# A change to a kernel

A Trainium2 kernel in Tile. Each change is traced through the code before it is run; then its result is given, and at the end why.

## The inputs

From the reference program:

~~~python
D_MODEL = 2048
BATCH = 1
SEQ = 256
DEPTH = 1
GRID_W = 64
HEAD_DIM = 128
N_HEADS = D_MODEL // HEAD_DIM
N_HEADS_NA = N_HEADS // 4
N_HEADS_DIL = N_HEADS - N_HEADS_NA
W_NA = N_HEADS_NA * HEAD_DIM
W_DIL = N_HEADS_DIL * HEAD_DIM
NA_ROWS = 8
NA_COLS = 16
NA_QCOLS = 16
NA_KCOLS = NA_QCOLS + NA_COLS
DIL_PAIRS = ((128, 1), (512, 4), (2048, 16))
D_FF = 5632
PLE_DIM = 256
ROPE_THETA = 10000.0
EPS = 1e-6
NEG = -1e30
kernel_name = "hymba_style_na_dilated_macaron_encoder"
_drawn_inputs = setup_inputs
def setup_inputs(seed: int = 0) -> dict:
    key = jax.random.key(seed)
    ks = jax.random.split(key, 24)
    D = D_MODEL
    f32 = jnp.float32
    def nrm(k, shape, scale):
        return jax.random.normal(k, shape, f32) * scale
    def gain(k):
        return 1.0 + 0.05 * jax.random.normal(k, (DEPTH, D), f32)
    return {
        "x": nrm(ks[0], (BATCH, SEQ, D), 1.0),
        "p": nrm(ks[1], (DEPTH, BATCH, SEQ, PLE_DIM), 1.0),
        "ffn1_pre_g": gain(ks[2]),
        "ffn1_w_gate": nrm(ks[3], (DEPTH, D, D_FF), D ** -0.5),
        "ffn1_w_up": nrm(ks[4], (DEPTH, D, D_FF), D ** -0.5),
        "ffn1_w_down": nrm(ks[5], (DEPTH, D_FF, D), D_FF ** -0.5),
        "ffn1_post_g": gain(ks[6]),
        "mix_pre_g": gain(ks[7]),
        "w_qkv": nrm(ks[8], (DEPTH, D, 3 * D), D ** -0.5),
        "na_rpb": nrm(ks[9], (DEPTH, N_HEADS_NA, 2 * NA_ROWS - 1, 2 * NA_COLS - 1), 0.1),
        "out_g": gain(ks[10]),
        "w_o": nrm(ks[11], (DEPTH, D, D), D ** -0.5),
        "mix_post_g": gain(ks[12]),
        "ffn2_pre_g": gain(ks[13]),
        "ffn2_w_gate": nrm(ks[14], (DEPTH, D, D_FF), D ** -0.5),
        "ffn2_w_up": nrm(ks[15], (DEPTH, D, D_FF), D ** -0.5),
        "ffn2_w_down": nrm(ks[16], (DEPTH, D_FF, D), D_FF ** -0.5),
        "ffn2_post_g": gain(ks[17]),
        "ple_pre_g": gain(ks[18]),
        "w_ple_gate": nrm(ks[19], (DEPTH, D, D), D ** -0.5),
        "w_ple_proj": nrm(ks[20], (DEPTH, PLE_DIM, D), PLE_DIM ** -0.5),
        "ple_post_g": gain(ks[21]),
    }
def setup_inputs(seed=0):
    import zlib
    import numpy as np
    out = dict(_drawn_inputs(seed))
    spreads = {}
    factors = {'ffn2_pre_g': 2.84, 'ffn2_post_g': 4.12, 'ple_pre_g': 18.896, 'ple_post_g': 3.03}
    for name, (base, spread) in spreads.items():
        noise = np.random.default_rng([zlib.crc32(name.encode()), seed]).standard_normal(out[name].shape)
        drawn = base * np.exp(spread * noise) if base else spread * noise
        out[name] = __import__('jax').numpy.asarray(drawn.astype(out[name].dtype))
    for name, factor in factors.items():
        out[name] = (out[name] * factor).astype(out[name].dtype)
    return out
~~~

## The kernel

This version passes the check below.

~~~python
from contextlib import ExitStack
import concourse.bass as bass
import concourse.tile as tile
from concourse import mybir
from concourse.masks import make_identity
from concourse._compat import with_exitstack
F32 = mybir.dt.float32
F32R = mybir.dt.float32r
AF = mybir.ActivationFunctionType
ALU = mybir.AluOpType
AX = mybir.AxisListType
PSUM = bass.MemoryType.PSUM
P = 128
D = 2048
S = 256
NT = S // P
DFF = 5632
PLE = 256
HD = 128
GW = 64
NB = 512
KB = NB // P
EPS = 1e-6
SUPER = 8
MID = 3
BIG = 3.0e38
@with_exitstack
def encoder_layer(ctx: ExitStack, tc: tile.TileContext, a: dict, out: bass.AP):
    nc = tc.nc
    const = ctx.enter_context(tc.tile_pool(name="const", bufs=1))
    resid = ctx.enter_context(tc.tile_pool(name="resid", bufs=1))
    acts = ctx.enter_context(tc.tile_pool(name="acts", bufs=1))
    wpool = ctx.enter_context(tc.tile_pool(name="wpool", bufs=3))
    work = ctx.enter_context(tc.tile_pool(name="work", bufs=2))
    small = ctx.enter_context(tc.tile_pool(name="small", bufs=4))
    ps_acc = ctx.enter_context(tc.tile_pool(name="ps_acc", bufs=4, space=PSUM))
    ps_tr = ctx.enter_context(tc.tile_pool(name="ps_tr", bufs=2, space=PSUM))
    ps_o = ctx.enter_context(tc.tile_pool(name="ps_o", bufs=2, space=PSUM))
    ident = const.tile([P, P], F32, name="ident")
    make_identity(nc, ident)
    mhalf = const.tile([P, 16], F32, name="mhalf")
    nc.gpsimd.memset(mhalf, -0.5)
    nc.scalar.activation(mhalf[:, 15:], mhalf[:, :1], AF.Copy, scale=mhalf[:, :1])
    def load_rows(w, r0, n, c0, pool=wpool, bufs=3):
        raw = pool.tile([P, 4, NB], F32, name="raw", bufs=bufs)
        rows_ = w[r0 : r0 + n * P, c0 : c0 + NB]
        raw_loads.append(nc.sync.dma_start(raw[:, :n], rows_.rearrange("(k p) n -> p k n", p=P)))
        return raw
    def split(raw):
        n = raw.shape[1]
        wh = wpool.tile([P, 2, NB], F32R, name="wh", bufs=6)
        wl = wpool.tile([P, 2, NB], F32R, name="wl", bufs=6)
        splits[:] = [
            nc.scalar.copy(wh[:, :n], raw),
            nc.vector.tensor_tensor(wl[:, :n], raw, wh[:, :n].bitcast(F32), op=ALU.subtract),
        ]
        return [(wh[:, i], wl[:, i]) for i in range(n)]
    def load_parts(w, r0, nk, c0):
        parts = []
        for k0 in range(0, nk, 4):
            n = min(4, nk - k0)
            raw = load_rows(w, r0 + k0 * P, n, c0)
            for j in range(0, n, 2):
                parts += split(raw[:, j : min(j + 2, n)])
        return parts
    def mac(acc, xs, parts, first=False, last=False, low_last=False):
        if low_last:
            for i, ((xh, xl), (wh, wl)) in enumerate(zip(xs, parts)):
                nc.tensor.matmul(acc, xh, wh, start=first and i == 0, stop=False)
                nc.tensor.matmul(acc, xh, wl, start=False, stop=False)
            for i, ((xh, xl), (wh, wl)) in enumerate(zip(xs, parts)):
                nc.tensor.matmul(acc, xl, wh, start=False, stop=last and i == len(parts) - 1)
            return
        for i, ((xh, xl), (wh, wl)) in enumerate(zip(xs, parts)):
            lead, tail = first and i == 0, last and i == len(parts) - 1
            nc.tensor.matmul(acc, xh, wh, start=lead, stop=False, skip_group_check=True)
            nc.tensor.matmul(acc, xl, wh, start=False, stop=False, skip_group_check=True)
            nc.tensor.matmul(acc, xh, wl, start=False, stop=tail, skip_group_check=True)
    def of_tile(lhs, t):
        tok = slice(t * P, (t + 1) * P)
        return [(hi[:, tok], lo[:, tok]) for hi, lo in lhs]
    later, raw_loads, splits, ffn_pool, sums_pool = [], [], [], [None], [None]
    def product(
        acc, lhs, w, r0, c0, first=True, last=True, steps=None, ahead=None, mid=None, jobs=True, low_last=False
    ):
        nk = len(lhs)
        s0 = 0
        for n in steps or [nk % SUPER] * (nk % SUPER > 0) + [SUPER] * (nk // SUPER):
            if ahead is not None:
                ahead(s0)
            parts = load_parts(w, r0 + s0 * P, n, c0)
            for t in range(NT):
                xs = of_tile(lhs[s0 : s0 + n], t)
                lead, tail = first and s0 == 0, last and s0 + n == nk
                cut = n - MID if mid is not None and t == NT - 1 and s0 + n == nk else 0
                if cut > 0:
                    mac(acc[t], xs[:cut], parts[:cut], first=lead)
                    lead = False
                if mid is not None and t == NT - 1 and s0 + n == nk:
                    mid()
                cut = max(cut, 0)
                mac(acc[t], xs[cut:], parts[cut:], first=lead, last=tail, low_last=low_last)
            s0 += n
            if jobs:
                run_later()
    def halves(lhs, a_, b_):
        n = len(lhs) // 2
        for r0 in (0, n):
            for acc, w, c0 in (a_, b_):
                product(
                    acc, lhs[r0 : r0 + n], w, r0 * P, c0, first=r0 == 0, last=r0 > 0, steps=[KB, KB],
                    low_last=True,
                )
    def run_later():
        for job in later:
            job()
        later.clear()
    def pair_product(lhs, sums, wa, ca, wb, cb, fill):
        k1, k2 = slice(0, KB), slice(KB, 2 * KB)
        a11, a12, a22 = of_tile(lhs[k1], 0), of_tile(lhs[k2], 0), of_tile(lhs[k2], 1)
        s1, s2, s3, s4 = sums
        def bank(name):
            return ps_acc.tile([P, NB], F32, name=f"pair_{name}", tag="acc")
        def kept(name, x):
            t = ffn_pool[0].tile([P, NB], F32, name=name, tag="part", bufs=4)
            nc.scalar.copy(t, x)
            return t
        def blocks(w, k, c):
            raw = ffn_pool[0].tile([P, KB, NB], F32, name="raw_b", bufs=4)
            rows_ = w[k * P : (k + KB) * P, c : c + NB]
            raw_loads.append(nc.sync.dma_start(raw, rows_.rearrange("(k p) n -> p k n", p=P)))
            return raw
        def split4(raw):
            return split(raw[:, :2]) + split(raw[:, 2:])
        def add(out_, x, y, op=ALU.add):
            nc.vector.tensor_tensor(out_, x, y, op=op)
        def rest(w, k, c, accs_, last=False):
            parts = load_parts(w, k * P, KB, c)
            for t, acc, lead in accs_:
                mac(acc, of_tile(lhs[k : k + KB], t), parts, first=lead, last=last)
        ra1, rb1 = blocks(wa, 0, ca), blocks(wb, 0, cb)
        rb2 = blocks(wb, KB, cb)
        g1, u0 = bank("g1"), bank("u0")
        mac(g1, a11, split4(ra1), first=True, last=True)
        g0_ = kept("g0_s", g1)
        add(ra1, ra1, rb1)
        mac(u0, s1, split4(ra1), first=True, last=True)
        u1_ = kept("u1_s", u0)
        run_later()
        add(ra1, ra1, rb2)
        mac(g1, s2, split4(ra1), last=True)
        u0_ = kept("u0_s", g1)
        fill()
        u1 = bank("u1")
        rest(wb, 2 * KB, cb, [(1, u1, True), (0, u0, False)])
        mac(u0, s4, split4(rb2))
        add(rb2, rb1, rb2)
        ra2 = blocks(wa, KB, ca)
        fill()
        rest(wb, 3 * KB, cb, [(1, u1, False), (0, u0, False)], last=True)
        add(u0_, u0, u0_, ALU.subtract)
        mac(g1, s3, split4(rb2), last=True)
        add(u1_, u1_, g1, ALU.subtract)
        add(u1_, u1, u1_)
        fill()
        g0 = bank("g0")
        mac(g0, a12, split4(ra2), first=True)
        add(ra1, ra1, ra2)
        mac(g1, a22, split4(ra1))
        fill()
        for k in (2 * KB, 3 * KB):
            rest(wa, k, ca, [(0, g0, False), (1, g1, False)], last=k == 3 * KB)
        assert len(lhs) == 4 * KB
        add(g0_, g0, g0_)
        return (g0_, g1), (u0_, u1_)
    def accs(name):
        return [ps_acc.tile([P, NB], F32, name=f"{name}{t}", tag="acc") for t in range(NT)]
    def gain(pool, g, c0, name, tag, bufs):
        t = pool.tile([P, NB], F32, name=name, tag=tag, bufs=bufs)
        nc.sync.dma_start(t, bass.AP(tensor=g.tensor, offset=g.offset + c0, ap=[[0, P], [1, NB]]))
        return t
    def rsqrt_mean(v, n, scale):
        m = small.tile([P, 1], F32, name="m")
        r = small.tile([P, 1], F32, name="r", bufs=30)
        c = scale * scale
        nc.vector.tensor_reduce(m, v, axis=AX.X, op=ALU.add)
        nc.vector.tensor_scalar(m, m, c / n, c * EPS, op0=ALU.mult, op1=ALU.add)
        nc.gpsimd.tensor_tensor(r, m, mhalf[:, :1], op=ALU.pow)
        return r
    def squares(x, acc_col):
        sq = work.tile([P, NB], F32, name="sq", tag="sq")
        nc.scalar.activation(sq, x, AF.Square, accum_out=acc_col)
    def transposed_split(x, hi, lo, t, g=None, pool=work, tag="sq", bufs=2):
        tr = ps_tr.tile([P, KB, P], F32, name="tr", tag="tr")
        for k in range(KB):
            nc.tensor.transpose(tr[:, k], x[:, k * P : (k + 1) * P], ident)
        tok = slice(t * P, (t + 1) * P)
        if g is not None:
            y = pool.tile([P, KB, P], F32, name="y_g", tag=tag, bufs=bufs)
            nc.vector.tensor_tensor(y, tr, g.unsqueeze(2).broadcast_to([P, KB, P]), op=ALU.mult)
            tr = y
        nc.scalar.copy(hi[:, :, tok], tr)
        nc.vector.tensor_tensor(lo[:, :, tok], tr, hi[:, :, tok].bitcast(F32), op=ALU.subtract)
        return tr
    def token_sums(*parts):
        n_all = sum(p_[0].shape[1] for p_ in parts)
        hi, lo = (
            sums_pool[0].tile([P, 2, 2, n_all, P], F32R, name=f"sums_{x}", tag=f"sums_{x}", bufs=1) for x in "hl"
        )
        k0 = 0
        for a11, a12, a21, a22 in parts:
            n = a11.shape[1]
            y = [work.tile([P, 2, 2, P], F32, name="y_s", tag="sq")[:, :, :n] for _ in range(2)]
            nc.vector.tensor_tensor(y[0][:, 0], a21, a22, op=ALU.subtract)
            nc.vector.tensor_tensor(y[0][:, 1], y[0][:, 0], a11, op=ALU.subtract)
            nc.vector.tensor_tensor(y[1][:, 0], a11, a21, op=ALU.subtract)
            nc.vector.tensor_tensor(y[1][:, 1], a12, y[0][:, 1], op=ALU.add)
            for i in range(2):
                hi_, lo_ = (x[:, i, :, k0 : k0 + n] for x in (hi, lo))
                nc.scalar.copy(hi_, y[i])
                nc.vector.tensor_tensor(lo_, y[i], hi_.bitcast(F32), op=ALU.subtract)
            k0 += n
        return [
            [(hi[:, i, j, k], lo[:, i, j, k]) for k in range(n_all)]
            for i in range(2)
            for j in range(2)
        ]
    def new_split(pool, name, bufs):
        hi = pool.tile([P, KB, S], F32R, name=f"{name}_h", tag=f"{name}_h", bufs=bufs)
        lo = pool.tile([P, KB, S], F32R, name=f"{name}_l", tag=f"{name}_l", bufs=bufs)
        return hi, lo
    def rows(blocks):
        return [(hi[:, k], lo[:, k]) for hi, lo in blocks for k in range(KB)]
    h = resid.tile([P, NT, D], F32, name="h")
    row_g = const.tile([P, 5, D // P], F32, name="row_g")
    nc.sync.dma_start(row_g, a["row_gT"].rearrange("p (i k) -> p i k", i=5))
    xT = a["xT"].rearrange("(k p) s -> p k s", p=P)
    x_blocks = [new_split(acts, "u", D // NB) for _ in range(D // NB)]
    x_first = []
    def load_x(k):
        if k % 2:
            return
        hi, lo = (u[:, k % KB : k % KB + 2] for u in x_blocks[k // KB])
        if k < 2 * KB:
            xb = ffn_pool[0].tile([P, 2, S], F32, name="xb", tag="part", bufs=4)
        else:
            xb = ffn_pool[0].tile([P, 2, S], F32, name="xb", tag="gs", bufs=2)
        nc.sync.dma_start(xb, xT[:, k : k + 2])
        for i in range(2):
            g = row_g[:, 0, k + i : k + i + 1]
            nc.scalar.activation(hi[:, i], xb[:, i], AF.Copy, scale=g)
            nc.vector.scalar_tensor_tensor(
                lo[:, i], xb[:, i], g, hi[:, i].bitcast(F32), op0=ALU.mult, op1=ALU.subtract
            )
        if k < 2 * KB:
            x_first.append(xb)
    def load_h(k):
        t = k // KB - 1
        if not 0 <= t < NT:
            return
        with tc.issue_after(raw_loads[-1].ins):
            nc.sync.dma_start(h[:, t], a["x"][t * P : (t + 1) * P])
    def prenorm_factor(t):
        ss = small.tile([P, D // NB], F32, name="ssh")
        for b in range(D // NB):
            squares(h[:, t, b * NB : (b + 1) * NB], ss[:, b : b + 1])
        return rsqrt_mean(ss, D, 1.0)
    last_f = {}
    def residual(fg, ssf, scale, blocks, rs, g, sums=None, y_pool=None):
        blocks += [new_split(acts, "u", D // NB) for _ in range(D // NB)]
        r, y0 = [], []
        for b0 in range(0, D // NB, 2):
            for t in range(NT):
                if b0 == 0:
                    r.append(rsqrt_mean(ssf[t], D, scale))
                for b in range(b0, b0 + 2):
                    cols = slice(b * NB, (b + 1) * NB)
                    fg_t = last_f.pop(t) if b == D // NB - 1 and t in last_f else fg[:, t, cols]
                    nc.vector.scalar_tensor_tensor(
                        h[:, t, cols], fg_t, r[t], h[:, t, cols], op0=ALU.mult, op1=ALU.add
                    )
                    y = transposed_split(
                        h[:, t, cols], *blocks[b], t, g[:, b * KB : (b + 1) * KB],
                        **(dict(pool=y_pool, tag="y0", bufs=4) if b < 2 and y_pool is not None else {}),
                    )
                    if b < 2:
                        y0.append(y)
                yield
        if sums is not None:
            later.append(
                lambda: sums.extend(token_sums(*([y[:, i : i + 2] for y in y0] for i in (0, 2))))
            )
        later.append(lambda: rs.extend(prenorm_factor(t) for t in range(NT)))
    def square_sums():
        return [small.tile([P, D // NB], F32, name="ssf") for _ in range(NT)]
    def swiglu(pool, f, ssf, res, blocks, rs, sums, w_gate, w_up, w_down, g_post):
        lhs = rows(blocks)
        ffn_pool[0] = pool
        f0 = 0
        def gated(x, t):
            y = pool.tile([P, NB], F32, name="gs", bufs=2)
            nc.scalar.activation(y, x, AF.Silu, scale=rs[t])
            return y
        def down_out(nb, b, t, acc, gp=None):
            f_t = f[:, t, b * NB : (b + 1) * NB]
            if nb == 0:
                nc.scalar.copy(f_t, acc)
            else:
                nc.vector.tensor_tensor(f_t, f_t, acc, op=ALU.add)
            if gp is not None:
                squares(f_t, ssf[t][:, b : b + 1])
                fg = f_t
                if b == D // NB - 1:
                    fg = last_f[t] = pool.tile([P, NB], F32, name="fg", tag="gs", bufs=2)
                nc.vector.tensor_tensor(fg, f_t, gp, op=ALU.mult)
        def down(nb, b, hid):
            acc = [ps_o.tile([P, NB], F32, name=f"down{t}", tag="o") for t in range(NT)]
            parts = load_parts(w_down, nb * NB, KB, b * NB)
            for t in range(NT):
                mac(acc[t], of_tile(rows([hid]), t), parts, first=True, last=True)
                down_out(nb, b, t, acc[t])
        nbs, waiting = DFF // NB, []
        def fill():
            if waiting and (job := waiting.pop(0)) is not None:
                job()
        for nb in range(nbs):
            c0 = nb * NB
            if True:
                if nb > 0:
                    gate, up = pair_product(lhs, sums, w_gate, c0, w_up, c0, fill)
                    gs = [gated(gate[t], t) for t in range(NT)]
                else:
                    gate, up = accs("gate"), accs("up")
                    if rs is None:
                        steps = [1, 1, 2, 4, 4, 4]
                        def ahead_gate(k):
                            for j in range(k, k + (4 if k >= KB else 1)):
                                load_x(j)
                        def ahead_up(k):
                            load_h(k)
                            if k == KB:
                                with tc.issue_after(splits[0].ins), tc.issue_after(splits[1].ins):
                                    for i, x in enumerate(x_first):
                                        g = row_g[:, 0, 2 * i : 2 * i + 2].unsqueeze(2).broadcast_to([P, 2, S])
                                        nc.vector.tensor_tensor(x, x, g, op=ALU.mult)
                                    half = [slice(t * P, (t + 1) * P) for t in range(NT)]
                                    sums[:] = token_sums(
                                        *([x[:, :, h_] for h_ in half for x in x_first[i::2]] for i in (0, 1))
                                    )
                        product(gate, lhs, w_gate, 0, c0, steps=steps, ahead=ahead_gate)
                        product(up, lhs, w_up, 0, c0, steps=[4] * 4, ahead=ahead_up)
                        rs = [prenorm_factor(t) for t in range(NT)]
                        gs = [gated(gate[t], t) for t in range(NT)]
                    else:
                        halves(lhs, (gate, w_gate, c0), (up, w_up, c0))
                        gs = [gated(gate[t], t) for t in range(NT)]
                hid = new_split(pool, "hid", 2)
                for t in range(NT):
                    y = up[t] if nb > 0 else pool.tile([P, NB], F32, name="hm", tag="part", bufs=4)
                    nc.vector.scalar_tensor_tensor(y, up[t], rs[t], gs[t], op0=ALU.mult, op1=ALU.mult)
                    later.append(lambda y=y, s_=hid, t=t: transposed_split(y, *s_, t))
            if nb < nbs - 1:
                waiting = [lambda b=b, nb=nb, h_=hid: down(nb, b, h_) for b in range(D // NB)]
                if nb == nbs - 2:
                    waiting[1:1], waiting[3:3] = [None], [None]
        for job in waiting:
            job()
        run_later()
        for b in range(D // NB):
            gp = gain(pool, g_post, b * NB, "g_post", "part", 4)
            acc = accs("down")
            def mid():
                down_out(nb, b, 0, acc[0], gp)
                if b == D // NB - 1:
                    next(res)
            product(acc, rows([hid]), w_down, nb * NB, b * NB, mid=mid)
            down_out(nb, b, 1, acc[1], gp)
    with tc.tile_pool(name="ffn1", bufs=2) as pool:
        f = pool.tile([P, NT, D], F32, name="f", bufs=1)
        sums_pool[0] = pool
        ssf, u_blocks, u_rs = square_sums(), [], []
        res = residual(f, ssf, 2.0, u_blocks, u_rs, row_g[:, 1])
        swiglu(
            pool, f, ssf, res, x_blocks, None, [],
            a["ffn1_w_gate"], a["ffn1_w_up"], a["ffn1_w_down"], a["ffn1_post_g"],
        )
        list(res)
    rs = u_rs
    mix = ctx.enter_context(ExitStack())
    pool = mix.enter_context(tc.tile_pool(name="mix", bufs=1))
    with ExitStack() as att:
        mconst = att.enter_context(tc.tile_pool(name="mconst", bufs=1))
        attn = att.enter_context(tc.tile_pool(name="attn", bufs=1))
        dil_bias = mconst.tile([P, NT, S], F32, name="dil_bias")
        nc.sync.dma_start(dil_bias, a["dil_bias"].rearrange("(t p) k -> p t k", p=P))
        na_mask = attn.tile([P, NT, S], F32, name="na_mask", tag="y", bufs=2)
        nc.sync.dma_start(na_mask, a["na_mask"].rearrange("(t p) k -> p t k", p=P))
        na_bias = [
            pool.tile([P, KB, S], F32, name="na_bias", tag=f"hid_{x}", bufs=4) for x in "hl"
        ]
        for t in range(NT):
            nc.sync.dma_start(na_bias[t], a["na_bias"][t * P : (t + 1) * P].rearrange("p (h k) -> p h k", h=KB))
            mask = na_mask[:, t].unsqueeze(1).broadcast_to([P, KB, S])
            nc.vector.tensor_tensor(na_bias[t], na_bias[t], mask, op=ALU.add)
        rope = mconst.tile([P, NT, 2, HD], F32, name="rope")
        nc.sync.dma_start(rope, a["rope"].rearrange("(t p) c d -> p t c d", p=P))
        lhs = rows(u_blocks)
        rq = []
        def query_factor():
            for t in range(NT):
                r = small.tile([P, 1], F32, name="rq", bufs=2)
                nc.vector.tensor_scalar(r, rs[t], HD**-0.5, 0.0, op0=ALU.mult, op1=ALU.add)
                rq.append(r)
        later.append(query_factor)
        def heads_transposed(acc, fac, rotate, name):
            hi, lo = (attn.tile([P, KB, S], F32R, name=f"{name}_{x}") for x in "hl")
            def turn(y, t):
                tr = ps_tr.tile([P, KB, P], F32, name="tr", tag="tr")
                for k in range(KB):
                    nc.tensor.transpose(tr[:, k], y[:, k].rearrange("p a d -> p (a d)"), ident)
                tok = slice(t * P, (t + 1) * P)
                nc.scalar.copy(hi[:, :, tok], tr)
                nc.vector.tensor_tensor(lo[:, :, tok], tr, hi[:, :, tok].bitcast(F32), op=ALU.subtract)
            for t in range(NT):
                y = attn.tile([P, KB, 2, HD // 2], F32, name="y", tag="y", bufs=2)
                src = acc[t].rearrange("p (h a d) -> p h a d", a=2, d=HD // 2)
                if rotate:
                    z = work.tile([P, KB, 2, HD // 2], F32, name="z", tag="sq")
                    cos = rope[:, t, 0].unsqueeze(1).broadcast_to([P, KB, HD])
                    nsin = rope[:, t, 1, : HD // 2].unsqueeze(1).broadcast_to([P, KB, HD // 2])
                    sin = rope[:, t, 1, HD // 2 :].unsqueeze(1).broadcast_to([P, KB, HD // 2])
                    nc.vector.scalar_tensor_tensor(
                        y.rearrange("p h a d -> p h (a d)"), acc[t].rearrange("p (h d) -> p h d", d=HD),
                        fac[t], cos, op0=ALU.mult, op1=ALU.mult,
                    )
                    nc.vector.scalar_tensor_tensor(
                        z[:, :, 0], src[:, :, 1], fac[t], nsin, op0=ALU.mult, op1=ALU.mult
                    )
                    nc.vector.scalar_tensor_tensor(
                        z[:, :, 1], src[:, :, 0], fac[t], sin, op0=ALU.mult, op1=ALU.mult
                    )
                    nc.vector.tensor_tensor(y, y, z, op=ALU.add)
                else:
                    nc.scalar.activation(y, src, AF.Copy, scale=fac[t])
                later.append(lambda y=y, t=t: turn(y, t))
            return hi, lo
        def attend(qT, kT, v, bias, o_split, g):
            for t in range(NT):
                tok = slice(t * P, (t + 1) * P)
                o = ps_o.tile([P, KB, HD], F32, name="o", tag="o")
                den = small.tile([P, KB], F32, name="den")
                for h0 in range(0, KB, 2):
                    sc = ps_tr.tile([P, 2, S], F32, name="sc", tag="tr")
                    pr = attn.tile([P, 2, S], F32, name="pr", bufs=2)
                    for j in range(2):
                        hh = h0 + j
                        for i, (x, y) in enumerate(((0, 0), (1, 0), (0, 1))):
                            nc.tensor.matmul(
                                sc[:, j], qT[x][:, hh, tok], kT[y][:, hh], start=i == 0, stop=i == 2
                            )
                    for j in range(2):
                        hh = h0 + j
                        sb = attn.tile([P, S], F32, name="sb", bufs=2)
                        nmax = small.tile([P, 1], F32, name="nmax")
                        nc.vector.tensor_tensor_reduce(
                            sb, sc[:, j], bias(t, hh), -1.0, BIG,
                            op0=ALU.add, op1=ALU.min, accum_out=nmax,
                        )
                        nc.scalar.activation(
                            pr[:, j], sb, AF.Exp, bias=nmax, scale=-1.0, accum_out=den[:, hh : hh + 1]
                        )
                    pt = ps_tr.tile([P, 2, NT, P], F32, name="pt", tag="tr")
                    for j in range(2):
                        for kt in range(NT):
                            nc.tensor.transpose(pt[:, j, kt], pr[:, j, kt * P : (kt + 1) * P], ident)
                    pts = attn.tile([P, 2, NT, P], F32, name="pts", bufs=2)
                    nc.scalar.copy(pts, pt)
                    for j in range(2):
                        hh = h0 + j
                        for kt in range(NT):
                            nc.tensor.matmul(
                                o[:, hh], pts[:, j, kt], v[:, kt, hh * HD : (hh + 1) * HD],
                                start=kt == 0, stop=kt == NT - 1,
                            )
                sq = work.tile([P, KB, HD], F32, name="sq", tag="sq")
                nc.scalar.activation(sq, o, AF.Square)
                ss = small.tile([P, KB], F32, name="sso")
                nc.vector.tensor_reduce(ss, sq, axis=AX.X, op=ALU.add)
                d2 = small.tile([P, KB], F32, name="d2")
                nc.vector.scalar_tensor_tensor(d2, den, HD * EPS, den, op0=ALU.mult, op1=ALU.mult)
                nc.vector.tensor_tensor(ss, ss, d2, op=ALU.add)
                nc.vector.tensor_scalar(ss, ss, 1.0 / HD, 0.0, op0=ALU.mult, op1=ALU.add)
                ro = small.tile([P, KB], F32, name="ro")
                nc.gpsimd.tensor_tensor(ro, ss, mhalf[:, :KB], op=ALU.pow)
                on = attn.tile([P, KB, HD], F32, name="on", bufs=2)
                nc.vector.tensor_tensor(
                    on, o, ro.unsqueeze(2).broadcast_to([P, KB, HD]), op=ALU.mult
                )
                on = on.rearrange("p h d -> p (h d)")
                later.append(lambda on=on, t=t: transposed_split(on, *o_split, t, g, pool=pool, tag="y0"))
        w_na, w_dil = 4 * HD, 12 * HD
        o_blocks = []
        for g in range(4):
            if g == 0:
                c = (0, w_na, 2 * w_na)
            else:
                c = tuple(3 * w_na + i * w_dil + (g - 1) * NB for i in range(3))
            if g == 0:
                acc, acc_k = accs("q"), accs("k")
                halves(lhs, (acc, a["w_qkv"], c[0]), (acc_k, a["w_qkv"], c[1]))
                qT = heads_transposed(acc, rq, g > 0, "qT")
                kT = heads_transposed(acc_k, rs, g > 0, "kT")
            else:
                acc = accs("q")
                product(acc, lhs, a["w_qkv"], 0, c[0])
                qT = heads_transposed(acc, rq, g > 0, "qT")
                acc = accs("k")
                product(acc, lhs, a["w_qkv"], 0, c[1])
                kT = heads_transposed(acc, rs, g > 0, "kT")
            acc = accs("v")
            product(acc, lhs, a["w_qkv"], 0, c[2])
            v = attn.tile([P, NT, NB], F32, name="v")
            for t in range(NT):
                nc.scalar.activation(v[:, t], acc[t], AF.Copy, scale=rs[t])
            o_split = new_split(pool, "hid", 4)
            if g == 0:
                bias = lambda t, hh: na_bias[t][:, hh]
            else:
                bias = lambda t, hh: dil_bias[:, t]
            attend(qT, kT, v, bias, o_split, row_g[:, 4, g * KB : (g + 1) * KB])
            o_blocks.append(o_split)
    lhs = rows(o_blocks)
    ffn2 = ctx.enter_context(ExitStack())
    f_pool = sums_pool[0] = ffn2.enter_context(tc.tile_pool(name="f2", bufs=1, side="right"))
    pool2 = mix.enter_context(tc.tile_pool(name="mix_f", bufs=1))
    f = f_pool.tile([P, NT, D], F32, name="f")
    ssf, u_blocks, u_sums, rs = square_sums(), [], [], []
    res = residual(f, ssf, 1.0, u_blocks, rs, row_g[:, 2], u_sums, pool2)
    early = 12
    def mix_out(b, acc, t, gp):
        squares(acc[t], ssf[t][:, b : b + 1])
        nc.vector.tensor_tensor(f[:, t, b * NB : (b + 1) * NB], acc[t], gp, op=ALU.mult)
    started = []
    for b in range(2):
        acc = accs("mo")
        product(acc, lhs[:early], a["w_o"], 0, b * NB, last=False, jobs=b > 0)
        started.append(acc)
    for b in range(D // NB):
        gp = gain(pool2, a["mix_post_g"], b * NB, "g_post", "gain", 2)
        acc = started[b] if b < 2 else accs("mo")
        def mid():
            mix_out(b, acc, 0, gp)
            if b == D // NB - 1:
                next(res)
        k0 = early if b < 2 else 0
        product(acc, lhs[k0:], a["w_o"], k0 * P, b * NB, first=k0 == 0, mid=mid)
        mix_out(b, acc, 1, gp)
    list(res)
    mix.close()
    p_h = f_pool.tile([P, PLE // P, S], F32R, name="p_h")
    p_l = f_pool.tile([P, PLE // P, S], F32R, name="p_l")
    with tc.tile_pool(name="ffn2", bufs=2) as pool:
        pT = pool.tile([P, PLE // P, S], F32, name="pT", tag="part", bufs=4)
        nc.sync.dma_start(pT, a["pT"].rearrange("(k p) s -> p k s", p=P))
        nc.scalar.copy(p_h, pT)
        nc.vector.tensor_tensor(p_l, pT, p_h.bitcast(F32), op=ALU.subtract)
        f = f_pool.tile([P, NT, D], F32, name="f")
        ssf, ple_blocks, ple_rs = square_sums(), [], []
        res = residual(f, ssf, 2.0, ple_blocks, ple_rs, row_g[:, 3])
        swiglu(
            pool, f, ssf, res, u_blocks, rs, u_sums,
            a["ffn2_w_gate"], a["ffn2_w_up"], a["ffn2_w_down"], a["ffn2_post_g"],
        )
    pool = ctx.enter_context(tc.tile_pool(name="ple", bufs=1))
    p_rows = [(p_h[:, k], p_l[:, k]) for k in range(PLE // P)]
    pp = []
    for b in range(D // NB):
        acc = accs("pp")
        product(acc, p_rows, a["w_ple_proj"], 0, b * NB)
        for t in range(NT):
            y = pool.tile([P, NB], F32, name="pp", bufs=NT * D // NB)
            nc.scalar.copy(y, acc[t])
            pp.append(y)
    list(res)
    ffn2.close()
    rs = ple_rs
    lhs = rows(ple_blocks)
    z = pool.tile([P, NT, D], F32, name="z")
    ssz = square_sums()
    for b in range(D // NB):
        cols = slice(b * NB, (b + 1) * NB)
        gp = gain(pool, a["ple_post_g"], b * NB, "g_post", "gain", 2)
        if b < 2:
            if b == 0:
                pg = [accs("pg"), accs("pg")]
                halves(lhs, *((pg[i], a["w_ple_gate"], i * NB) for i in range(2)))
            acc = pg[b]
        else:
            acc = accs("pg")
            product(acc, lhs, a["w_ple_gate"], 0, b * NB)
        for t in range(NT):
            s = pool.tile([P, NB], F32, name="sig", bufs=2)
            nc.scalar.activation(s, acc[t], AF.Sigmoid, scale=rs[t])
            nc.vector.tensor_tensor(s, s, pp[b * NT + t], op=ALU.mult)
            squares(s, ssz[t][:, b : b + 1])
            nc.vector.tensor_tensor(z[:, t, cols], s, gp, op=ALU.mult)
    for t in range(NT):
        r = rsqrt_mean(ssz[t], D, 1.0)
        for b in range(D // NB):
            cols = slice(b * NB, (b + 1) * NB)
            nc.vector.scalar_tensor_tensor(
                z[:, t, cols], z[:, t, cols], r, h[:, t, cols], op0=ALU.mult, op1=ALU.add
            )
            nc.sync.dma_start(out[t * P : (t + 1) * P, cols], z[:, t, cols])
def _shape_constants():
    import numpy as np
    inv = np.float32(10000.0) ** (-np.arange(0, HD, 2, dtype=np.float32) / np.float32(HD))
    ang = np.arange(S, dtype=np.float32)[:, None] * inv.astype(np.float32)[None, :]
    cos, sin = np.cos(ang).astype(np.float32), np.sin(ang).astype(np.float32)
    rope = np.stack([cos, cos, -sin, sin], axis=1).reshape(S, 2, HD)
    i, j = np.arange(S)[:, None], np.arange(S)[None, :]
    count = np.zeros((S, S), np.int64)
    for window, dil in ((128, 1), (512, 4), (2048, 16)):
        reach = window // (2 * dil)
        count += ((i - j) % dil == 0) & (np.abs(i // dil - j // dil) <= reach)
    dil_bias = np.where(count > 0, np.log(np.maximum(count, 1)), -1e30).astype(np.float32)
    qc, kc = np.arange(S)[:, None] % GW, np.arange(S)[None, :] % GW
    q0 = np.clip(qc - 8, 0, GW - 16)
    na_mask = np.where((kc >= q0) & (kc < q0 + 16), 0.0, -1e30).astype(np.float32)
    return {"rope": rope, "dil_bias": dil_bias, "na_mask": na_mask}
def _bias_rows(rpb):
    import numpy as np
    i, j = np.arange(S)[:, None], np.arange(S)[None, :]
    dr = j // GW - i // GW + 7
    dc = np.clip(j % GW - i % GW + 15, 0, 30)
    return rpb[:, dr, dc].transpose(1, 0, 2).reshape(S, -1)
_WEIGHTS = [
    "ffn1_w_gate", "ffn1_w_up", "ffn1_w_down", "w_qkv", "w_o",
    "ffn2_w_gate", "ffn2_w_up", "ffn2_w_down", "w_ple_gate", "w_ple_proj",
]
_ROW_GAINS = ["ffn1_pre_g", "mix_pre_g", "ffn2_pre_g", "ple_pre_g", "out_g"]
_GAINS = ["ffn1_post_g", "mix_post_g", "ffn2_post_g", "ple_post_g"]
def kernel(**inputs):
    import numpy as np
    import concourse.bacc as bacc
    from concourse.bass_utils import run_bass_kernel_spmd
    x = np.asarray(inputs["x"])[0]
    arrays = {
        "x": x,
        "xT": x.T,
        "pT": np.asarray(inputs["p"])[0, 0].T,
        "row_gT": np.concatenate(
            [np.asarray(inputs[n])[0].reshape(D // P, P).T for n in _ROW_GAINS], axis=1
        ),
        "na_bias": _bias_rows(np.asarray(inputs["na_rpb"])[0]),
    }
    for name in _WEIGHTS + _GAINS:
        arrays[name] = np.asarray(inputs[name])[0]
    arrays.update(_shape_constants())
    arrays = {k: np.ascontiguousarray(v) for k, v in arrays.items()}
    nc = bacc.Bacc("TRN2", target_bir_lowering=False, num_devices=1, dynamic_dma_scratch_size=512)
    aps = {
        k: nc.dram_tensor(f"in_{k}", v.shape, mybir.dt.from_np(v.dtype), kind="ExternalInput").ap()
        for k, v in arrays.items()
    }
    out = nc.dram_tensor("out", (S, D), F32, kind="ExternalOutput").ap()
    with tile.TileContext(nc) as tc:
        encoder_layer(tc, aps, out)
    r = run_bass_kernel_spmd(nc, [{f"in_{k}": v for k, v in arrays.items()}], core_ids=[0])
    return r.results[0]["out"].reshape(1, S, D)
~~~

## The check

Each version is built for the chip and then run in the instruction-level simulator with its race detector on. The run must end, and the outputs must be finite and agree with the reference within bounds. A version can fail by a data race, a semaphore race, a deadlock, NaN or inf, wrong values, a read of memory that it has not written, or a refusal by the build. The simulator fills memory that was never written with NaN and refuses most reads of bytes that still belong to an earlier tile. Tile gives a tile its slot at its first write; tiles of one tag take their slots in the order in which the code first writes them, while other ready work may be reordered; a deadlock over slots is found when the kernel is built.

## Change 1, to the kernel above

~~~diff
--- before.py
+++ after.py
@@ -15,6 +15,7 @@
 S = 256
 NT = S // P
 DFF = 5632
+FF_GROUPS = (2, 2, 2, 2, 2, 1)
 PLE = 256
 HD = 128
 GW = 64
@@ -115,7 +116,7 @@
         for job in later:
             job()
         later.clear()
-    def pair_product(lhs, sums, wa, ca, wb, cb, fill):
+    def pair_product(lhs, sums, wa, ca, wb, cb):
         k1, k2 = slice(0, KB), slice(KB, 2 * KB)
         a11, a12, a22 = of_tile(lhs[k1], 0), of_tile(lhs[k2], 0), of_tile(lhs[k2], 1)
         s1, s2, s3, s4 = sums
@@ -150,24 +151,20 @@
         add(ra1, ra1, rb2)
         mac(g1, s2, split4(ra1), last=True)
         u0_ = kept("u0_s", g1)
-        fill()
         u1 = bank("u1")
         rest(wb, 2 * KB, cb, [(1, u1, True), (0, u0, False)])
         mac(u0, s4, split4(rb2))
         add(rb2, rb1, rb2)
         ra2 = blocks(wa, KB, ca)
-        fill()
         rest(wb, 3 * KB, cb, [(1, u1, False), (0, u0, False)], last=True)
         add(u0_, u0, u0_, ALU.subtract)
         mac(g1, s3, split4(rb2), last=True)
         add(u1_, u1_, g1, ALU.subtract)
         add(u1_, u1, u1_)
-        fill()
         g0 = bank("g0")
         mac(g0, a12, split4(ra2), first=True)
         add(ra1, ra1, ra2)
         mac(g1, a22, split4(ra1))
-        fill()
         for k in (2 * KB, 3 * KB):
             rest(wa, k, ca, [(0, g0, False), (1, g1, False)], last=k == 3 * KB)
         assert len(lhs) == 4 * KB
@@ -301,33 +298,12 @@
             y = pool.tile([P, NB], F32, name="gs", bufs=2)
             nc.scalar.activation(y, x, AF.Silu, scale=rs[t])
             return y
-        def down_out(nb, b, t, acc, gp=None):
-            f_t = f[:, t, b * NB : (b + 1) * NB]
-            if nb == 0:
-                nc.scalar.copy(f_t, acc)
-            else:
-                nc.vector.tensor_tensor(f_t, f_t, acc, op=ALU.add)
-            if gp is not None:
-                squares(f_t, ssf[t][:, b : b + 1])
-                fg = f_t
-                if b == D // NB - 1:
-                    fg = last_f[t] = pool.tile([P, NB], F32, name="fg", tag="gs", bufs=2)
-                nc.vector.tensor_tensor(fg, f_t, gp, op=ALU.mult)
-        def down(nb, b, hid):
-            acc = [ps_o.tile([P, NB], F32, name=f"down{t}", tag="o") for t in range(NT)]
-            parts = load_parts(w_down, nb * NB, KB, b * NB)
-            for t in range(NT):
-                mac(acc[t], of_tile(rows([hid]), t), parts, first=True, last=True)
-                down_out(nb, b, t, acc[t])
-        nbs, waiting = DFF // NB, []
-        def fill():
-            if waiting and (job := waiting.pop(0)) is not None:
-                job()
-        for nb in range(nbs):
-            c0 = nb * NB
-            if True:
+        for gi, ng in enumerate(FF_GROUPS):
+            hid = []
+            for nb in range(f0, f0 + ng):
+                c0 = nb * NB
                 if nb > 0:
-                    gate, up = pair_product(lhs, sums, w_gate, c0, w_up, c0, fill)
+                    gate, up = pair_product(lhs, sums, w_gate, c0, w_up, c0)
                     gs = [gated(gate[t], t) for t in range(NT)]
                 else:
                     gate, up = accs("gate"), accs("up")
@@ -354,27 +330,38 @@
                     else:
                         halves(lhs, (gate, w_gate, c0), (up, w_up, c0))
                         gs = [gated(gate[t], t) for t in range(NT)]
-                hid = new_split(pool, "hid", 2)
+                split_ = new_split(pool, "hid", 2)
                 for t in range(NT):
                     y = up[t] if nb > 0 else pool.tile([P, NB], F32, name="hm", tag="part", bufs=4)
                     nc.vector.scalar_tensor_tensor(y, up[t], rs[t], gs[t], op0=ALU.mult, op1=ALU.mult)
-                    later.append(lambda y=y, s_=hid, t=t: transposed_split(y, *s_, t))
-            if nb < nbs - 1:
-                waiting = [lambda b=b, nb=nb, h_=hid: down(nb, b, h_) for b in range(D // NB)]
-                if nb == nbs - 2:
-                    waiting[1:1], waiting[3:3] = [None], [None]
-        for job in waiting:
-            job()
-        run_later()
-        for b in range(D // NB):
-            gp = gain(pool, g_post, b * NB, "g_post", "part", 4)
-            acc = accs("down")
-            def mid():
-                down_out(nb, b, 0, acc[0], gp)
-                if b == D // NB - 1:
-                    next(res)
-            product(acc, rows([hid]), w_down, nb * NB, b * NB, mid=mid)
-            down_out(nb, b, 1, acc[1], gp)
+                    later.append(lambda y=y, s_=split_, t=t: transposed_split(y, *s_, t))
+                hid.append(split_)
+            last = gi == len(FF_GROUPS) - 1
+            hrows = rows(hid)
+            if ng == 1:
+                run_later()
+            for b in range(D // NB):
+                gp = gain(pool, g_post, b * NB, "g_post", "part", 4) if last else None
+                acc = accs("down")
+                def down_out(t):
+                    f_t = f[:, t, b * NB : (b + 1) * NB]
+                    if gi == 0:
+                        nc.scalar.copy(f_t, acc[t])
+                    else:
+                        nc.vector.tensor_tensor(f_t, f_t, acc[t], op=ALU.add)
+                    if last:
+                        squares(f_t, ssf[t][:, b : b + 1])
+                        fg = f_t
+                        if b == D // NB - 1:
+                            fg = last_f[t] = pool.tile([P, NB], F32, name="fg", tag="gs", bufs=2)
+                        nc.vector.tensor_tensor(fg, f_t, gp, op=ALU.mult)
+                def mid():
+                    down_out(0)
+                    if last and b == D // NB - 1:
+                        next(res)
+                product(acc, hrows, w_down, f0 * NB, b * NB, steps=[KB] * ng if b == 0 else None, mid=mid)
+                down_out(1)
+            f0 += ng
     with tc.tile_pool(name="ffn1", bufs=2) as pool:
         f = pool.tile([P, NT, D], F32, name="f", bufs=1)
         sums_pool[0] = pool
~~~

### Trace

1. Hunks in order.
 - `FF_GROUPS = (2, 2, 2, 2, 2, 1)`: a new constant.
 - `pair_product(lhs, sums, wa, ca, wb, cb)`: the `fill` parameter goes, along with its four calls.
 - `swiglu`: the old `down_out`, `down`, `waiting` and `fill` go. The `nb` loop is nested in a group loop over `gi, ng`. This touches `f0`, `c0`, and PSUM tag "o" (no longer used here).
 - Tail of the loop: `split_` (tags "hid_h"/"hid_l", `bufs=2`), list `hid`, `hrows`, a down product for each group in PSUM tag "acc", a new `down_out(t)`, `mid` on every product, and `f0 += ng`.

2. Names and ranges. `f0 = 0` stays as context in `swiglu`, so `range(f0, f0 + ng)` has a start. The groups give nb 0-1, 2-3, 4-5, 6-7, 8-9, 10. That sums to 11, and DFF/NB = 5632/512 = 11. The rows of `w_down` start at `f0 * NB` = 0, 1024, ..., 5120, with 8 blocks of 128 (4 in the last group); 5120 + 512 = 5632, exactly the end. `f0` is advanced only after the four products. The closures `down_out` and `mid` read `b`, `acc`, `gp`, `gi`, `last`, and all run inside the same `b` trip, so late binding shows current values. `gp` is None unless `last`, and is used only under `if last`. No stale name remains: `fill`, `nbs` and `waiting` have no other reader.

3. Is each hid half written before the matmul that reads it? Group 0:
 - nb=0 appends two jobs to `later`. nb=1 enters `pair_product`, whose `run_later()` after `u1_` writes hid 0.
 - nb=1 appends two more jobs, pending when the down products begin.
 - For b=0, `steps=[KB] * ng` is [4, 4]. The first step uses `lhs[0:4]`, hid 0, already written. Then `if jobs: run_later()` transposes nb=1 into hid 1. The second step reads `lhs[4:8]`, hid 1, after that.
 - For b=1..3, steps is None and nk=8, giving `[] + [8]`; both are written.
 A middle group (nb=4,5) is the same: `later` is empty on entry to nb=4, and nb=5's `run_later` writes hid 4. In the last group ng is 1, so the b=0 step would be [4] with no preceding `run_later`; `if ng == 1: run_later()` supplies the writes. Steps for b>0 are `[4] + []`. Every read follows its write in code, and Tile adds the wait.

4. Slots of hid, two per tag. Hid 2 is first written in nb=3's `run_later`, and needs the slot of hid 0. The last reader of hid 0 is group 0's product for b=3, earlier in the code. Hid 3 takes hid 1's slot on the same terms. Hid 10 takes the slot of hid 8, last read in group 4. Within a group both tiles are live, and two slots hold them. No tile waits on a reader that comes after it.

5. PSUM tag "acc", four banks of 2 KiB. At the end of nb=1, g1, u0, u1 and g0 hold the four. `add(u0_, u0, u0_, ...)`, `add(u1_, u1, u1_)`, `add(g0_, g0, g0_)` and the `gated(gate[t], t)` reads release them, all printed before `accs("down")`. Down b=0 takes two, b=1 two, b=2 waits for b=0's `down_out(0)` and `down_out(1)`, and so on. The next nb's g1 and u0 wait on evacuations already issued. Each holder's release depends only on earlier work, so no cycle forms. "ps_o" loses a user; total banks stay 4 + 2 + 2 = 8.

6. Does `mid` read a bank before its group closes? For nk=8, n=8 and t=1, cut is 5: t=0 has run all 8 with `stop` on the last, then five k of t=1 run in `acc[1]`, then `mid()` evacuates `acc[0]`, then three k finish. For [4, 4], `s0 + n == nk` holds only in the second step; cut is 1, and `lead` is False because s0=4. For the single step of the last group, cut is 1 with first=True, then `lead = False`, so the bits are cleared only once. The Trainium skill states in its PSUM page that a `first_mm` clears bits for its whole bank and quadrants; here each accumulator is its own bank, so the other token tile keeps its bits. VectorE (ScalarE in group 0) reads one bank while TensorE writes another.

7. Tag "part", four slots. nb=0 in ffn1 uses four `xb` tiles; their last reads are in `token_sums` at `k == KB` of the up product, ahead of `hm`. nb=1: two `hm` plus g0_s and u1_s fill four; `run_later` then reads the `hm` tiles, so u0_s gets a slot. After nb=1, u0_ and u1_ wait for their transposes, which now come in the down product's b=0 trip. No "part" tile is requested meanwhile, since the gain is fetched only when `last`. nb=2 takes g0_s, u1_s and u0_s: by then all of nb=1's are read. nb=3: u1_ and u0_ of nb=2 are pending, two slots remain for g0_s and u1_s, then `run_later` frees two. In the last group, `run_later()` precedes the first gain, so the DMA waiting for a slot on the sync queue never waits for something issued behind it: the slot's readers need only earlier loads.

8. Does removing the fills lose an order? They only called `down` jobs; no wait or buffer was attached. In `pair_product`, `raw_b` keeps ra1, rb1, rb2, ra2 in four slots, and u0's accumulation is unaffected. `sums` and `rs` for ffn2 come from `later` jobs run in `halves` of nb=0, before `gated` and before nb=1 unpacks `s1, s2, s3, s4`.

9. wpool: an 8-block step needs two `raw` of three and four `wh`/`wl` of six. The next step's first two splits fit and the rest wait for earlier matmuls, also when `mid` sits between. Nothing in `mid` takes a weight slot.

10. The value of `f`. gi=0 copies every `f[:, t, cols]` for four b and two t; gi=1..5 add. At gi=5, `squares` reads the completed sum before the gain multiplies it. The b=3 result goes to `last_f[t]` in tag "gs", whose two gate tiles were read by the `hm`-style product before. `next(res)` runs in `mid` of b=3 after `down_out(0)`, so `ssf[0]` has all four columns. Rows t=0, b=0 and 1 of `f` are final by then. `down_out(1)` for b=3 fills `ssf[1]` before the remaining residual steps in `list(res)`.

11. Operands and space. `scalar.copy(f_t, acc[t])` reads PSUM into SBUF; `tensor_tensor(f_t, f_t, acc[t])` has one PSUM input, the VectorE limit. Matmul columns are 512. No pool gains a tag or a buffer, so SBUF does not grow. The rounding differs only by accumulating 1024 rows in PSUM rather than 512 before the fp32 add.

12. Weighing. No race, unwritten read, slot cycle or wrong index was found. The riskiest new access is the b=0 read of the second hid half, whose transposes are still queued when the product starts; `steps=[KB] * ng if b == 0 else None` with `run_later()` between steps closes it, and `if ng == 1: run_later()` closes the odd group. The forecast is a pass.

Verdict before the run: it passes the check (chance of passing: 94 in 100).

### Result

The version passed the check. It also gave the right result on a Trainium2 chip.

## Why change 1 passed

A near version read memory that it had not written, or went out of bounds:

~~~text
RuntimeError: Attempt to read data for sbuf tensor hid_h_5181 (id: 887) accessed memory that's potentially conflicting with
  - hid_h_4245 (line 226, id: 729)
~~~

From that version to this one:

~~~diff
--- before.py
+++ after.py
@@ -339,4 +339,6 @@
             last = gi == len(FF_GROUPS) - 1
             hrows = rows(hid)
+            if ng == 1:
+                run_later()
             for b in range(D // NB):
                 gp = gain(pool, g_post, b * NB, "g_post", "part", 4) if last else None
~~~

The place most easily broken is the last group. There `ng` is 1, so `hid` holds only block 10, and its two `transposed_split` jobs still sit in `later` when the down products begin. For b=0, `steps=[KB] * ng` is `[4]`: `product` would issue the matmuls on `hrows` first and reach its own `run_later()` only after them. The lines `if ng == 1:` / `run_later()` put the `transposed_split` writes ahead of that read. In groups of two, hid 0 of the pair is written inside the second block's `pair_product`, and hid 1 by the `run_later()` between the two steps of `[4, 4]`.

The near version lacks exactly those two lines. Its message says a read of `hid_h_5181` touched memory conflicting with `hid_h_4245`: a tile of the `hid_h` tag read while the bytes still belonged to an earlier one. That fits block 10, which had not been written and so had taken no slot; the earlier tile is likely block 8, whose slot block 10 reuses under `bufs=2`. The message does not give the block numbers. The deciding rule, that a tile takes its slot at its first write and that such a read is refused, is the simulator's and Tile's stated behaviour; the order comes from the code.

The trace in hindsight. Step 3 decided it: it ran the last group, saw that `[4]` has no preceding `run_later`, and named the two added lines; the near version's run confirms this. Step 7 is right at "nb=1: two `hm` plus g0_s and u1_s fill four; `run_later` then reads the `hm` tiles": the order of requests holds, and its later claim, "No "part" tile is requested meanwhile, since the gain is fetched only when `last`", holds too, so nothing there fails. Step 10's "whose two gate tiles were read by the `hm`-style product before" is right. The pass settles the slot doubts of steps 4, 5, 7 and 9 for this build.

To carry over. When work deferred to a job list writes a tile, check for every group size, the odd last one included, that the list is run before the first matmul that reads the tile.
